# A change to a kernel

A Trainium2 kernel in raw Bass. Each change is traced through the code before it is run; then its result is given, and at the end why.

## The inputs

From the reference program:

~~~python
D_MODEL = 2048
BATCH = 1
SEQ = 256
DEPTH = 1
DEC_BATCH = 8
DEC_SEQ = 1
PAST_LEN = 2048
PAGE_SIZE = 128
RET_HEADS = 8
RET_DK = 128
RET_DV = 256
RET_QK = RET_HEADS * RET_DK
RET_V = RET_HEADS * RET_DV
RET_CHUNK = 128
ROPE_BASE = 10000.0
HG_HEADS = 8
HG_DK = 128
HG_DV = 128
HG_K = HG_HEADS * HG_DK
HG_V = HG_HEADS * HG_DV
HG_CHUNK = 16
D_FF = -(-8 * D_MODEL // (3 * 256)) * 256
EPS = 1e-6
IN_SIZES = [RET_QK, RET_QK, RET_V, RET_V, HG_K, HG_K, HG_V, HG_V, D_MODEL, D_MODEL]
IN_TOTAL = int(sum(IN_SIZES))
IN_OFFSETS = [int(o) for o in np.cumsum(IN_SIZES)[:-1]]
kernel_name = 'hybrid_retnet_hgrn2_step'
_drawn_inputs = setup_inputs
def setup_inputs(seed: int = 0) -> dict:
    key = jax.random.key(seed)
    ks = jax.random.split(key, 16)
    f32 = jnp.float32
    nrm = lambda k, shape, s: (jax.random.normal(k, shape, f32) * s)
    return {
        'x_prompt': nrm(ks[0], (BATCH, SEQ, D_MODEL), 1.0),
        'x_sample': nrm(ks[1], (DEC_BATCH, DEC_SEQ, D_MODEL), 1.0),
        'state_ret': nrm(ks[2], (DEPTH, DEC_BATCH, RET_HEADS, RET_DK, RET_DV), 0.5),
        'state_hgrn': nrm(ks[3], (DEPTH, DEC_BATCH, HG_HEADS, HG_DK, HG_DV), 0.5),
        'w_in': nrm(ks[4], (DEPTH, D_MODEL, IN_TOTAL), D_MODEL ** -0.5),
        'w_ret_out': nrm(ks[5], (DEPTH, RET_V, D_MODEL), RET_V ** -0.5),
        'w_hgrn_out': nrm(ks[6], (DEPTH, HG_V, D_MODEL), HG_V ** -0.5),
        'w_out': nrm(ks[7], (DEPTH, D_MODEL, D_MODEL), D_MODEL ** -0.5),
        'norm_mix': 1.0 + nrm(ks[8], (DEPTH, D_MODEL), 0.02),
        'norm_ffn': 1.0 + nrm(ks[9], (DEPTH, D_MODEL), 0.02),
        'hgrn_norm': 1.0 + nrm(ks[10], (DEPTH, HG_DV), 0.02),
        'hgrn_lb_logits': nrm(ks[11], (DEPTH + 1, HG_K), 0.5),
        'w_ffn_in': nrm(ks[12], (DEPTH, D_MODEL, 2 * D_FF), D_MODEL ** -0.5),
        'w_ffn_out': nrm(ks[13], (DEPTH, D_FF, D_MODEL), D_FF ** -0.5),
        'norm_final': 1.0 + nrm(ks[14], (D_MODEL,), 0.02),
    }
def setup_inputs(seed=0):
    import zlib
    import numpy as np
    out = dict(_drawn_inputs(seed))
    spreads = {}
    factors = {'norm_ffn': 4.061, 'hgrn_norm': 7.63, 'norm_final': 2.783}
    for name, (base, spread) in spreads.items():
        noise = np.random.default_rng([zlib.crc32(name.encode()), seed]).standard_normal(out[name].shape)
        drawn = base * np.exp(spread * noise) if base else spread * noise
        out[name] = __import__('jax').numpy.asarray(drawn.astype(out[name].dtype))
    for name, factor in factors.items():
        out[name] = (out[name] * factor).astype(out[name].dtype)
    return out
~~~

## The kernel

This version passes the check below. Parts that the changes do not touch are left out, as marked.

~~~python
from contextlib import ExitStack
import concourse.bass as bass
from concourse import mybir
ALU = mybir.AluOpType
ACT = mybir.ActivationFunctionType
F32 = mybir.dt.float32
F32R = mybir.dt.float32r
I32 = mybir.dt.int32
AX = mybir.AxisListType
P = 128
D = 2048
KT = D // P
NP = 256
NS = 8
T = NP + NS
H = 8
DK = 128
RV = 256
HV = 128
FF = 5632
FT = FF // P
EPS = 1e-6
NLEV = 7
RQ, RK, RVO, RG = 0, 1024, 2048, 4096
HQ, HF, HI, HG = 6144, 7168, 8192, 9216
GA, GB = 10240, 12288
RING = 4
CK = 4
WARM = 12
SLOT = 264
LINE = 256
HEAD_CHUNKS, MERGE_CHUNKS, PAIR_CHUNKS, IN_CHUNKS, OUT_CHUNKS = 20, 14, 4, 8, 11
C_MERGE = H * HEAD_CHUNKS
C_WOUT = C_MERGE + 8 * MERGE_CHUNKS
C_FIN = C_WOUT + 8 * PAIR_CHUNKS
C_FOUT = C_FIN + (FT // 2) * IN_CHUNKS
C_END = C_FOUT + 8 * OUT_CHUNKS
A_MERGE, B_MERGE = 3 * H, 2 * H
A_WOUT, B_WOUT = A_MERGE + 8, B_MERGE + 8
A_FIN, B_FIN = A_WOUT + 4, B_WOUT + 4
A_FOUT, B_FOUT = A_FIN + FT // 2, B_FIN + FT // 2
# ... lines 42 to 44 left out
K_ROPE = 0
K_MASK = K_ROPE + 4 * T
K_CARRY = K_MASK + H * P
K_LEVEL = K_CARRY + H * P
K_IDENT = K_LEVEL + NLEV * P
K_KDEC = K_IDENT + 2 * P
K_GAMMA = K_KDEC + 2 * H
K_SIZE = K_GAMMA + H
K_PIECES = (K_MASK, K_MASK + 3 * NP, K_MASK + 6 * NP, K_SIZE)
H_PHASE, RO_PHASE, HO_PHASE, M_PHASE, H2_PHASE, HID_PHASE = 192, 192, 192, 192, 192, 32
DVE_STORES = [(0, 2), (2, 2), (4, 2), (6, 2), (8, 1), (9, 1)]
POOL_STORES = [(10, 1), (11, 2), (13, 2), (15, 1)]
RES0 = 19
V_MIX, V_FFN, V_FINAL, V_HG, V_LB = 0, KT, 2 * KT, 3 * KT, 3 * KT + 1
V_SIZE = V_LB + 2 * H
def halves(ap, s):
    v = ap.rearrange("p (b two s) -> p b two s", two=2, s=s)
    return v[:, :, 0, :], v[:, :, 1, :]
def build(nc, consts, vectors, xT, w_in, w_ret, w_hg, w_out, w_fin, w_fout, s_ret, s_hg,
          yT, ret_p, hg_p, ret_s, hg_s):
    with ExitStack() as ctx:
        def sem(name):
            return ctx.enter_context(nc.semaphore(name))
        def alloc(stack, name, shape, dt=F32):
            return stack.enter_context(nc.sbuf_tensor(name, shape, dt))
        def at_phase(stack, name, shape, phase, dt=F32):
            gap = (phase - -(-nc.sbuf_base // 32) * 32) % LINE
            if gap:
                alloc(stack, f"{name}_gap", [P, gap // 4])
            return alloc(stack, name, shape, dt)
        def ring(name, dt=F32):
            slots = at_phase(ctx, name, [P, RING, CK, SLOT], 0, dt)
            return [slots[:, s, :, 0:256] for s in range(RING)]
        raw, hi, lo = ring("raw"), ring("hi", F32R), ring("lo", F32R)
        ones = alloc(ctx, "ones", [P, P])
        head_mean = alloc(ctx, "head_mean", [P, 2, 64])
        vec = alloc(ctx, "vec", [P, V_SIZE])
        rms_inv = alloc(ctx, "rms_inv", [P, T])
        epsilon = alloc(ctx, "epsilon", [P, 1])
        table_load = alloc(ctx, "table_load", [P, 2])
        early = ExitStack()
        h_hi = at_phase(early, "h_hi", [P, KT, T], H_PHASE, F32R)
        h_lo = at_phase(early, "h_lo", [P, KT, T], H_PHASE, F32R)
        ret_o = alloc(early, "ret_o", [P, 2 * H, T])
        hg_o = alloc(early, "hg_o", [P, H, T])
        heads = ExitStack()
        cst = alloc(heads, "cst", [P, K_SIZE])
        lb = alloc(heads, "lb", [P, H])
        omlb = alloc(heads, "omlb", [P, H])
        lb_tmp = alloc(heads, "lb_tmp", [P, 4, H])
        q_only = alloc(heads, "q_only", [P, 2, NS * 16 + 1])
        hq_only = alloc(heads, "hq_only", [P, 2, NS * 16 + 1])
        norm_tmp = ExitStack()
        x_in = alloc(norm_tmp, "x_in", [P, KT, T])
        x_sq = alloc(norm_tmp, "x_sq", [P, KT, T])
        norm_tmp.close()
        forget = alloc(heads, "forget", [P, T])
        hkey = alloc(heads, "hkey", [P, T])
        hkey_back = alloc(heads, "hkey_back", [P, P])
        hval_back = alloc(heads, "hval_back", [P, P])
        hquery = alloc(heads, "hquery", [P, T])
        hig = alloc(heads, "hig", [P, 2, T])
# ... lines 107 to 155 left out
        ro_hi = at_phase(merge, "ro_hi", [P, 2 * H, T], RO_PHASE, F32R)
        ro_lo = at_phase(merge, "ro_lo", [P, 2 * H, T], RO_PHASE, F32R)
        ho_hi = at_phase(merge, "ho_hi", [P, H, T], HO_PHASE, F32R)
        ho_lo = at_phase(merge, "ho_lo", [P, H, T], HO_PHASE, F32R)
        m_hi = at_phase(merge, "m_hi", [P, KT, T], M_PHASE, F32R)
        m_lo = at_phase(merge, "m_lo", [P, KT, T], M_PHASE, F32R)
        merge.close()
        early.close()
        late = ExitStack()
        x2 = alloc(late, "x2", [P, KT, T])
        sq = alloc(late, "sq", [P, 2, T])
        sq_sum = alloc(late, "sq_sum", [P, 2, T])
        gate_sig = alloc(late, "gate_sig", [P, 2, T])
        gate = alloc(late, "gate", [P, 2, T])
        gate_up = alloc(late, "gate_up", [P, 2, T])
        h2_f = alloc(late, "h2_f", [P, 2, T])
        h2_hi = at_phase(late, "h2_hi", [P, KT, T], H2_PHASE, F32R)
        h2_lo = at_phase(late, "h2_lo", [P, KT, T], H2_PHASE, F32R)
        hid_hi = at_phase(late, "hid_hi", [P, FT, T], HID_PHASE, F32R)
        hid_lo = at_phase(late, "hid_lo", [P, FT, T], HID_PHASE, F32R)
        late.close()
        c_rope = cst[:, K_ROPE:K_ROPE + 4 * T].rearrange("p (a c t) -> p a c t", a=2, c=2)
        c_ident = cst[:, K_IDENT:K_IDENT + P]
        c_level = cst[:, K_LEVEL:K_LEVEL + NLEV * P].bitcast(I32).rearrange("p (l b j) -> p l b j", l=NLEV, b=2)
        c_diag = cst[:, K_IDENT:K_IDENT + 2 * P].rearrange("p (b n) -> p b n", b=2)
        c_kdec = cst[:, K_KDEC:K_KDEC + 2 * H].rearrange("p (b h) -> p b h", b=2)
        def psum(name, banks):
            return ctx.enter_context(nc.psum_tensor(name, [P, banks, 512], F32))
        pA = psum("pA", 2)
        pB = psum("pB", 2)
        p4 = psum("p4", 1)
        p56 = psum("p56", 2)
        p7 = psum("p7", 1)
        pC = [p56[:, 0, 0:T], p56[:, 1, 0:T]]
        pD = [p4[:, 0, 0:T], p7[:, 0, 0:T]]
        pair_a = [pA[:, 0, 0:T], pA[:, 1, 0:T]]
        pair_b = [pB[:, 0, 0:T], pB[:, 1, 0:T]]
        raw_full = [sem(f"raw_full{i}") for i in range(RING)]
        raw_half = [sem(f"raw_half{i}") for i in range(RING)]
        hi_done = sem("hi_done")
        split_done = sem("split_done")
        chunk_used = sem("chunk_used")
        a_free, b_free = sem("a_free"), sem("b_free")
# ... lines 199 to 205 left out
        sumsq_done = sem("sumsq_done")
        std_done = sem("std_done")
        inv_done = sem("inv_done")
# ... lines 209 to 228 left out
        sample_outputs = sem("sample_outputs")
        outputs_squared = sem("outputs_squared")
        squares_summed = sem("squares_summed")
        o_root_inverted, o_inv_done = sem("o_root_inverted"), sem("o_inv_done")
        normed = sem("normed")
        state_in_ret, state_in_hg = sem("state_in_ret"), sem("state_in_hg")
        state_out = sem("state_out")
        prompt_out_ret, prompt_out_hg = sem("prompt_out_ret"), sem("prompt_out_hg")
        o_hi_done, o_split = sem("o_hi_done"), sem("o_split")
        ga_done, gb_done = sem("ga_done"), sem("gb_done")
        m_step = sem("m_step")
        m_hi_done, m_done = sem("m_hi_done"), sem("m_done")
        c_free, d_free = sem("c_free"), sem("d_free")
        x_again = sem("x_again")
        res_step = sem("res_step")
        h2_scaled, h2_hi_done, h2_done = sem("h2_scaled"), sem("h2_hi_done"), sem("h2_done")
        gate_sig_done = sem("gate_sig_done")
        gate_step = sem("gate_step")
        hid_hi_done, hid_done = sem("hid_hi_done"), sem("hid_done")
        y_gain = sem("y_gain")
        y_scaled, y_out = sem("y_scaled"), sem("y_out")
        inv_copied, y_scaled_by_pool = sem("inv_copied"), sem("y_scaled_by_pool")
        first_tile = sem("first_tile")
        ret_mid_full, ret_mid_done = sem("ret_mid_full"), sem("ret_mid_done")
        hg_mid_full, hg_mid_done = sem("hg_mid_full"), sem("hg_mid_done")
        hg_end_full, hg_end_done = sem("hg_end_full"), sem("hg_end_done")
        carried = sem("carried")
        x_first, first_raw = sem("x_first"), [sem(f"first_raw{i}") for i in range(3)]
        v_dram = nc.dram_tensor("v_rows", [H, NS, RV], F32, kind="Internal").ap()
        hv_dram = nc.dram_tensor("hv_rows", [H, NS, HV], F32, kind="Internal").ap()
        def rows(w):
            return w.rearrange("(c k p) n -> c p k n", k=CK, p=P)
        v_in, v_ret, v_hg, v_out = rows(w_in), rows(w_ret), rows(w_hg), rows(w_out)
        v_fin, v_fout = rows(w_fin), rows(w_fout)
        def half(i, first, col, t):
            return v_in[i][:, :, first + 1024 * t:][:, :, bass.ds(col, 128)]
        def stage_of(i, first):
            if first and 13 <= i <= 17:
                return (None, 13, 14, 15, 16)[i - 13]
            return i
        block = ctx.enter_context(nc.Block())
        @block.sync
        def _(sp):
            sp.sem_inc(prompt_out_ret, 16)
            sp.sem_inc(prompt_out_hg, 16)
            sp.sem_inc(state_out, 32)
            def load_x(i):
                sp.dma_start(x_in[:, 4 * i:4 * i + 4, :], xT[:, 4 * i:4 * i + 4, :]).then_inc(x_in_full[i], 16)
            def load(k, c, src):
                sp.wait_ge(split_done, c + 1)
                sp.dma_start(raw[k % RING], src).then_inc(raw_full[k % RING], 16)
            def load_halves(k, c, first, col, i=None):
                s, i = k % RING, k % 4 if i is None else i
                sp.wait_ge(split_done, c + 1)
                sp.dma_start(raw[s][:, :, 0:128], half(i, first, col, 0)).then_inc(raw_full[s], 16)
                sp.dma_start(raw[s][:, :, 128:256], half(i, first, col, 1)).then_inc(raw_half[s], 16)
            def columns(k, c, view, n, col, first=0):
                for i in range(n):
                    load(k + i, c + i, view[i][:, :, first:][:, :, bass.ds(col, 256)])
            def load_ret_states(h, part):
                if part == 0:
                    sp.wait_ge(state_out, h * 32 + 32)
                two = slice(2 * part, 2 * part + 2)
                sp.dma_start(S_ret[:, two, :], s_ret[two, bass.ds(h, 1), :, :].rearrange("b h d e -> d (b h) e")
                             ).then_inc(state_in_ret, 16)
            def load_hg_states(h, part):
                two = slice(2 * part, 2 * part + 2)
                sp.dma_start(S_hg[:, two, :], s_hg[two, bass.ds(h, 1), :, :].rearrange("b h d e -> d (b h) e")
                             ).then_inc(state_in_hg, 16)
            def load_consts(first, last, done):
                sp.dma_start(cst[:, first:last], consts[:, first:last]).then_inc(done, 16)
# ... lines 300 to 347 left out
            with sp.Fori(0, 4) as it:
                for u in range(2):
                    columns(4 * u, it * 8 + (C_WOUT + 4 * u), v_out, 4, it * 512, 256 * u)
                    if u == 0:
                        sp.wait_ge(chunk_used, C_WOUT + RING)
                        sp.dma_start(x2[:, bass.ds(it * 4, 4), :], xT[:, bass.ds(it * 4, 4), :]).then_inc(x_again, 16)
            with sp.Fori(0, FT // 2) as j:
                columns(0, j * 8 + C_FIN, v_fin, 4, j * 256)
# ... lines 356 to 364 left out
        def _(act):
            copy = nc.scalar.copy
            fn = nc.scalar.activation
            def split_hi(k, c, n, halves_in=None):
                for i in range(n):
                    s = (k + i) % RING
                    act.wait_ge(raw_full[s], 16 * ((c + i) // RING + 1) if isinstance(c, int)
                                else (c + i - s) * 4 + 16)
                    if halves_in is not None:
                        act.wait_ge(raw_half[s], halves_in)
                    act.wait_ge(chunk_used, c + (i + 1))
                    copy(hi[s], raw[s]).then_inc(hi_done, 1)
# ... lines 377 to 382 left out
            def square(i):
                fn(x_sq[:, 4 * i:4 * i + 4, :], x_in[:, 4 * i:4 * i + 4, :], ACT.Square).then_inc(x_squared, 1)
            def gained_tile_hi(k):
                return fn(h_hi[:, k, :], x_in[:, k, :], ACT.Copy, scale=vec[:, V_MIX + k:V_MIX + k + 1])
            def gained_hi(i):
                act.wait_ge(x_in_full[i], 16)
                for k in range(4 * i, 4 * i + 4):
                    last = gained_tile_hi(k)
                last.then_inc(h_hi_done, 1)
# ... lines 392 to 409 left out
            def rms_root(n):
                act.wait_ge(sumsq_done, n)
                fn(rms_inv[:], p4[:, 0, 0:T], ACT.Sqrt, bias=epsilon[:], scale=1.0 / D).then_inc(std_done, 1)
            def tail(i, h):
                if i == 0:
                    act.wait_ge(sample_outputs, h * 2)
                    fn(o_sq[:, 0:2, :], oT[:], ACT.Square).then_inc(outputs_squared, 1)
                    fn(o_sq[:, 2, :], ohT[:], ACT.Square).then_inc(outputs_squared, 1)
                elif i == 2:
                    act.wait_ge(p56_full, h * N56 + (SS2 + 1 - N56))
                    fn(o_root[:], p56[:, 0, 0:T], ACT.Sqrt, bias=epsilon[:]).then_inc(p56_free, 1)
            def spread_norms(h):
                act.wait_ge(o_root_inverted, h)
                for n in range(2):
                    for part in (slice(0, 64), slice(64, 128)):
                        copy(o_inv[part, n, :], o_root[64 * n:64 * n + 64, :]).then_inc(o_inv_done, 1)
            def gate_sigmoids(h):
                act.wait_ge(a_free, h * 3 + 2)
                fn(hq_sig[:], hqf[:, 0, :], ACT.Sigmoid).then_inc(hqf_sig, 1)
                fn(z_sig[:], hqf[:, 1, :], ACT.Sigmoid).then_inc(hqf_sig, 1)
                fn(z_nsig[:], hqf[:, 1, :], ACT.Sigmoid, scale=-1.0).then_inc(hqf_sig, 1)
            def head(h, first=False):
                c = h * HEAD_CHUNKS
                for i in range(HEAD_CHUNKS):
# ... lines 434 to 471 left out
                    if i == (12 if first else 9):
                        if first:
                            act.wait_ge(cst_in, 48)
                        act.wait_ge(state_in_ret, h * 64 + 64)
                        fn(S_ret[:], S_ret[:], ACT.Copy, scale=cst[:, bass.ds(h + K_GAMMA, 1)]).then_inc(ret_scaled, 1)
                    elif i == (17 if first else 10):
                        act.wait_ge(state_in_hg, h * 64 + 64)
# ... lines 479 to 483 left out
                    elif i == 7:
                        act.wait_ge(chunk_used, c + (8 + RING))
                        copy(qk_raw[:], pB[:, :, 0:T]).then_inc(qk_copied, 1)
                        copy(qk_swap[0:64], pB[64:128, :, 0:T]).then_inc(qk_copied, 1)
                        copy(qk_swap[64:128], pB[0:64, :, 0:T]).then_inc(b_free, 1)
                    elif step == 15:
                        act.wait_ge(b_free, h * 2 + 3)
                        copy(hval_back[:], hig[:, 0, P:NP][:, ::-1]).then_inc(hval_turned, 1)
                        fn(hg_sig[:], hig[:, 1, :], ACT.Sigmoid).then_inc(hg_sig_done, 1)
                        act.wait_ge(normed, h * 4 + 4)
                        act.wait_ge(p4_full, h * N4 + (OR1 + 1))
                        copy(oT[:, :, 0:NP], p4[:, 0, :].rearrange("p (e n) -> p e n", e=2)).then_inc(p4_free, 1)
                        act.wait_ge(p7_free, h * N7 + (SF1 + 2))
                        act.dma_start(hv_dram[bass.ds(h, 1)].rearrange("h b e -> (h b) e"), hv_row[0:NS]
# ... lines 498 to 500 left out
                    elif step == 16:
                        act.wait_ge(p7_full, h * N7 + (TI2 + 1))
                        copy(hval_nat[:], p7[:, 0, 0:256].rearrange("p (b e) -> p b e", b=2))
                        copy(kbar_nat[:], p7[:, 0, 256:512].rearrange("p (b e) -> p b e", b=2)).then_inc(p7_free, 1)
                        act.wait_ge(hv_row_out, h * 16 + 16)
                        act.dma_start(hv_all[:], hv_dram[bass.ds(h, 1)].broadcast_to([P, NS, HV])).then_inc(hv_all_in, 16)
                    elif step == 14:
                        act.wait_ge(ret_mid_full, h + 1)
                        copy(S_mid[:], pA[:, 0, 0:RV]).then_inc(ret_mid_done, 1)
                        act.wait_ge(v_row_out, h * 16 + 16)
                        act.dma_start(v_all[:], v_dram[bass.ds(h, 1)].broadcast_to([P, NS, RV])).then_inc(v_all_in, 16)
                    elif i == 18:
                        act.wait_ge(hg_mid_full, h + 1)
                        copy(hg_mid[:], pB[:, 0, 0:HV]).then_inc(hg_mid_done, 1)
                    if i == 18:
                        act.wait_ge(ret_updated, h + 1)
                        act.dma_start(ret_s[:, bass.ds(h, 1), :, :].rearrange("b h d e -> d (b h) e"), S_ret[:]
                                      ).then_inc(state_out, 16)
                    elif i == 19:
                        act.wait_ge(a_free, h * 3 + 4)
                        fn(rg_sig[:], rg_gate[:], ACT.Sigmoid).then_inc(rg_sig_done, 1)
                        act.wait_ge(p4_full, h * N4 + (OH3 + 1))
                        copy(ohT[:, 0:NP], p4[:, 0, 0:NP]).then_inc(p4_free, 1)
                        act.wait_ge(hg_end_done, h + 1)
                        act.dma_start(hg_p[bass.ds(h, 1)].rearrange("h d e -> (h d) e"), hg_stage[:]
                                      ).then_inc(prompt_out_hg, 16)
                        act.wait_ge(p7_full, h * N7 + (RD3 + 1))
                        copy(o_rows[:], p7[:, 0, 0:384]).then_inc(p7_free, 1)
                        act.wait_ge(hg_updated, h + 1)
                        act.dma_start(hg_s[:, bass.ds(h, 1), :, :].rearrange("b h d e -> d (b h) e"), S_hg[:]
                                      ).then_inc(state_out, 16)
            head(0, first=True)
            with act.Fori(1, H) as h:
                head(h)
            def merge_two(it, first=False):
                for u in range(2):
                    c = it * (2 * MERGE_CHUNKS) + (C_MERGE + u * MERGE_CHUNKS)
                    for i in range(MERGE_CHUNKS):
                        split_hi(u * MERGE_CHUNKS + 4 + i, c + (4 + i), 1)
                        if first and u == 0:
# ... lines 541 to 548 left out
                            if 4 <= i < 8:
                                k = 4 * (i - 4)
                                copy(ro_hi[:, k:k + 4, :], ret_o[:, k:k + 4, :]).then_inc(o_hi_done, 1)
                            elif 8 <= i < 10:
                                k = 4 * (i - 8)
                                copy(ho_hi[:, k:k + 4, :], hg_o[:, k:k + 4, :]).then_inc(o_hi_done, 1)
                        if i == 3:
                            act.wait_ge(a_free, it * 2 + (A_MERGE + u + 2))
                            fn(ga_sig[:], ga_sig[:], ACT.Sigmoid).then_inc(ga_done, 1)
                        elif i == 7:
                            act.wait_ge(b_free, it * 2 + (B_MERGE + u + 2))
                            fn(gb_sig[:], gb_sig[:], ACT.Sigmoid).then_inc(gb_done, 1)
                    act.wait_ge(m_step, it * 4 + (2 * u + 2))
                    copy(m_hi[:, bass.ds(it * 4 + 2 * u, 2), :], m_a[:]).then_inc(m_hi_done, 1)
            merge_two(0, first=True)
            with act.Fori(1, 4) as it:
                merge_two(it)
            with act.Fori(0, 4) as it:
                for u in range(2):
                    split_hi(4 + 4 * u, it * 8 + (C_WOUT + 4 + 4 * u), 4)
                    act.wait_ge(h2_scaled, it * 2 + (u + 1))
                    copy(h2_hi[:, bass.ds(it * 4 + 2 * u, 2), :], h2_f[:]).then_inc(h2_hi_done, 1)
            def gate_pair(j, first=False):
                split_hi(4, j * 8 + (C_FIN + 4), 4)
                if first:
                    rms_root(2)
                act.wait_ge(a_free, j + (A_FIN + 2))
                fn(gate_sig[:], gate[:], ACT.Sigmoid).then_inc(gate_sig_done, 1)
                split_hi(8, j * 8 + (C_FIN + 8), 4)
                act.wait_ge(gate_step, j * 2 + 2)
                copy(hid_hi[:, bass.ds(j * 2, 2), :], gate_up[:]).then_inc(hid_hi_done, 1)
            gate_pair(0, first=True)
            with act.Fori(1, FT // 2) as j:
                gate_pair(j)
            for c in range(C_FOUT + RING, C_END):
                split_hi(c, c, 1)
            fn(table_load[:, 0:1], epsilon[:], ACT.Sqrt)
            rms_root(3)
            act.wait_ge(inv_done, 3)
            copy(p7[:, 0, 0:T], rms_inv[:]).then_inc(inv_copied, 1)
            for n, (k, size) in enumerate(POOL_STORES):
                act.wait_ge(y_scaled_by_pool, n + 1)
                act.dma_start(yT[:, k:k + size, :], x2[:, k:k + size, :]).then_inc(y_out, 16)
            act.wait_ge(y_out, 16 * (len(DVE_STORES) + len(POOL_STORES)))
        @block.gpsimd
        def _(pool):
            tt = nc.gpsimd.tensor_tensor
            pool.sem_inc(normed, 4)
            nc.gpsimd.memset(q_only[:], 0.0).then_inc(query_rows_clear, 1)
            nc.gpsimd.memset(hq_only[:], 0.0).then_inc(query_rows_clear, 1)
            for n, k in ((1, 4), (2, 8)):
                pool.wait_ge(x_squared, n + 1)
                if n == 2:
                    pool.wait_ge(squares_added, 1)
                tt(x_sq[:, 0:4, :], x_sq[:, 0:4, :], x_sq[:, k:k + 4, :], ALU.add).then_inc(squares_added, 1)
            steps = 2 + 5 * NLEV + 3
            def last_outputs(h):
                pool.wait_ge(o_inv_done, h * 4)
                tt(oT[:], oT[:], o_inv[:, 0:1, :].broadcast_to([P, 2, T]), ALU.mult).then_inc(normed, 1)
                tt(ohT[:], ohT[:], o_inv[:, 1, :], ALU.mult).then_inc(normed, 1)
                pool.wait_ge(normed, h * 4 + 2)
                tt(ret_o[:, bass.ds(h * 2 - 2, 2), :], oT[:], rg_gate[:], ALU.mult).then_inc(normed, 1)
                tt(hg_o[:, bass.ds(h - 1, 1), :].rearrange("p h t -> p (h t)"), ohT[:], hg_gate[:], ALU.mult
                   ).then_inc(normed, 1)
            def levels(h, first=False):
                count = [0]
                def step(ins):
                    count[0] += 1
                    ins.then_inc(products, 1)
                    pool.wait_ge(products, h * steps + count[0])
                pool.wait_ge(forget_done, h * 3 + 3)
                tt(q_lev[0][:].rearrange("p (b s) -> p b s", s=1), halves(hquery[:, 0:NP], 1)[1],
                   halves(forget[:, 0:NP], 1)[1], ALU.mult).then_inc(products, 1)
                nc.gpsimd.tensor_copy(run_f[:], forget[:, 0:NP]).then_inc(products, 1)
                count[0] += 2
                step(nc.gpsimd.memset(run_g[:], 1.0))
# ... lines 625 to 635 left out
                        count[0] += 1
                    tt(kl0, k0[:, 0:n], g0[:, 0:n], ALU.mult).then_inc(products, 1)
                    count[0] += 1
                    step(tt(kl1, k0[:, n:], g0[:, n:], ALU.mult))
                    step(tt(g0, g0, f1[:, :, s - 1:s].broadcast_to(shape), ALU.mult))
                    step(tt(f1, f1, f0[:, :, s - 1:s].broadcast_to(shape), ALU.mult))
                    if i == 1 and not first:
                        last_outputs(h)
                tt(q_lev[NLEV][:], hquery[:, P:NP], run_f[:, P:NP], ALU.mult).then_inc(products, 1)
                tt(kbar[:, 0:P], hkey[:, 0:P], run_g[:, 0:P], ALU.mult).then_inc(products, 1)
                count[0] += 2
                step(tt(kbar[:, P:NP][:, ::-1], hkey[:, P:NP], run_g[:, P:NP], ALU.mult))
                assert count[0] == steps
            levels(0, first=True)
            with pool.Fori(1, H) as h:
                levels(h)
            for g in range(8):
                pool.wait_ge(res_step, RES0 + 2 * g + (1 if g < 7 else 3))
                tt(x2[:, 2 * g:2 * g + 2, :], x2[:, 2 * g:2 * g + 2, :],
                   vec[:, V_FINAL + 2 * g:V_FINAL + 2 * g + 2].rearrange("p (k a) -> p k a", a=1
                   ).broadcast_to([P, 2, T]), ALU.mult).then_inc(y_gain, 1)
            pool.wait_ge(inv_done, 3)
            pool.wait_ge(y_gain, 8)
            for k, size in POOL_STORES:
                tt(x2[:, k:k + size, :], x2[:, k:k + size, :], rms_inv[:].rearrange("p (a t) -> p a t", a=1
                   ).broadcast_to([P, size, T]), ALU.mult).then_inc(y_scaled_by_pool, 1)
        @block.vector
        def _(dve):
            tt, ts = nc.vector.tensor_tensor, nc.vector.tensor_scalar
            stt = nc.vector.scalar_tensor_tensor
            def split_lo(k, c, n):
                for i in range(n):
                    s = (k + i) % RING
                    dve.wait_ge(hi_done, c + (i + 1))
                    tt(lo[s], raw[s], hi[s].bitcast(F32), ALU.subtract).then_inc(split_done, 1)
            dve.sem_inc(split_done, RING)
            nc.vector.memset(epsilon[:], EPS).then_inc(setup_done, 1)
            nc.vector.memset(ones[:], 1.0).then_inc(setup_done, 1)
            nc.vector.memset(head_mean[:, 0, :], 1.0 / RV).then_inc(setup_done, 1)
            nc.vector.memset(head_mean[:, 1, :], 1.0 / HV).then_inc(setup_done, 1)
            dve.wait_ge(vec_in, 16)
            logits = vec[:, V_LB:V_LB + 2 * H].rearrange("p (r h) -> p r h", r=2)
            tt(lb_tmp[:, 0, :], logits[:, 0, :], logits[:, 1, :], ALU.max).then_inc(lb_max, 1)
# ... lines 679 to 681 left out
            def gained_tile_lo(k):
                return stt(h_lo[:, k, :], x_in[:, k, :], vec[:, V_MIX + k:V_MIX + k + 1],
                           h_hi[:, k, :].bitcast(F32), ALU.mult, ALU.subtract)
            def gained_lo(i):
                dve.wait_ge(h_hi_done, 4 + i)
                for k in range(4 * i, 4 * i + 4):
                    last = gained_tile_lo(k)
                last.then_inc(h_done, 1)
# ... lines 690 to 707 left out
            def lower_bounds():
                dve.wait_ge(lb_exp, 1)
                tt(lb_tmp[:, 3, :], lb_tmp[:, 1, :], lb_tmp[:, 2, :], ALU.add).then_inc(lb_step, 1)
                dve.wait_ge(lb_step, 1)
                nc.vector.reciprocal(lb_tmp[:, 0, :], lb_tmp[:, 3, :]).then_inc(lb_step, 1)
                dve.wait_ge(lb_step, 2)
                tt(lb[:], lb_tmp[:, 1, :], lb_tmp[:, 0, :], ALU.mult).then_inc(lb_step, 1)
                dve.wait_ge(lb_step, 3)
                ts(omlb[:], lb[:], -1.0, 1.0, ALU.mult, ALU.add).then_inc(lb_step, 1)
            def add_squares(out, other, n):
                dve.wait_ge(x_squared, n)
                dve.wait_ge(squares_added, n - 2)
                tt(out, out, other, ALU.add).then_inc(squares_added, 1)
            def rms_reciprocal(n):
                dve.wait_ge(std_done, n)
                nc.vector.reciprocal(rms_inv[:], rms_inv[:]).then_inc(inv_done, 1)
                dve.wait_ge(inv_done, n)
            inv_pair = rms_inv[:].rearrange("p (a t) -> p a t", a=1).broadcast_to([P, 2, T])
            def place_queries(out, q):
                return nc.vector.tensor_copy(
                    out[:, :, 0:128].rearrange("p r (g j) -> p r g j", g=4)[:, :, :, 0],
                    q.rearrange("p (r g) -> p r g", r=2)).then_inc(queries_placed, 1)
            def level_psum(n):
                return p56[:, n // 4, (n % 4) * P:(n % 4) * P + P].rearrange("p (k j) -> p k j", k=2)
            def tail(i, h):
                if i == 0:
                    dve.wait_ge(p4_full, h * N4 + (TO4 + 1 - N4))
                    of_sample = p4[:, 0, 0:384].rearrange("p (e g r) -> p e r g", e=3, g=4)[:, :, 0:2]
                    nc.vector.tensor_copy(oT[:, :, NP:T].rearrange("p e (r g) -> p e r g", r=2), of_sample[:, 0:2]
                                          ).then_inc(sample_outputs, 1)
                    nc.vector.tensor_copy(ohT[:, NP:T].rearrange("p (r g) -> p r g", r=2), of_sample[:, 2]
                                          ).then_inc(sample_outputs, 1)
                    dve.wait_ge(sample_outputs, h * 2)
                    dve.sem_inc(p4_free, 1)
                    dve.wait_ge(outputs_squared, h * 2 - 1)
                    tt(o_sq[:, 0, :], o_sq[:, 0, :], o_sq[:, 1, :], ALU.add).then_inc(squares_summed, 1)
            def invert_norms(h):
                dve.wait_ge(p56_free, h * N56 + (SS2 + 2 - N56))
                nc.vector.reciprocal(o_root[:], o_root[:]).then_inc(o_root_inverted, 1)
            def forget_gates(h):
                dve.wait_ge(hqf_sig, h * 3 + 3)
                ts(forget[:], z_sig[:], omlb[:, bass.ds(h, 1)], lb[:, bass.ds(h, 1)], ALU.mult, ALU.add
                   ).then_inc(forget_done, 1)
                ts(hkey[:], z_nsig[:], omlb[:, bass.ds(h, 1)], None, ALU.mult).then_inc(forget_done, 1)
                dve.wait_ge(a_free, h * 3 + 2)
                tt(hquery[:], hqf[:, 0, :], hq_sig[:], ALU.mult).then_inc(forget_done, 1)
            def gate_parts(h, first=False):
                ts(hkey_back[:], z_nsig[:, P:NP][:, ::-1], omlb[:, bass.ds(h, 1)], None, ALU.mult).then_inc(hkey_turned, 1)
                dve.wait_ge(forget_done, h * 3 + 3)
                if first:
                    dve.wait_ge(query_rows_clear, 2)
                place_queries(hq_only, hquery[:, NP:T])
            def head(h, first=False):
                c = h * HEAD_CHUNKS
                for i in range(HEAD_CHUNKS):
# ... lines 763 to 880 left out
            def merge_two(it, first=False):
                for u in range(2):
                    c = it * (2 * MERGE_CHUNKS) + (C_MERGE + u * MERGE_CHUNKS)
                    for i in range(MERGE_CHUNKS):
# ... lines 885 to 891 left out
                        if first and u == 0:
# ... lines 893 to 895 left out
                            elif i == 3:
                                dve.wait_ge(o_inv_done, 4 * H)
                                tt(oT[:], oT[:], o_inv[:, 0:1, :].broadcast_to([P, 2, T]), ALU.mult).then_inc(normed, 1)
                                tt(ohT[:], ohT[:], o_inv[:, 1, :], ALU.mult).then_inc(normed, 1)
                                dve.wait_ge(normed, H * 4 + 1)
# ... lines 901 to 909 left out
                        if i == 11:
                            dve.wait_ge(chunk_used, c + (12 + RING))
                            dve.wait_ge(ga_done, it * 2 + (u + 1))
                            tt(m_a[:], p56[:, :, 0:T], ga_sig[:], ALU.mult).then_inc(c_free, 1)
                        elif i == 13:
                            dve.wait_ge(chunk_used, c + (14 + RING))
# ... lines 916 to 924 left out
            with dve.Fori(1, 4) as it:
                merge_two(it)
            nc.vector.memset(sq_sum[:], 0.0).then_inc(res_step, 1)
            def squares(x_pair, base):
                tt(sq[:], x_pair, x_pair, ALU.mult).then_inc(res_step, 1)
                dve.wait_ge(res_step, base + 1)
                tt(sq_sum[:], sq_sum[:], sq[:], ALU.add).then_inc(res_step, 1)
            with dve.Fori(0, 4) as it:
                for u in range(2):
# ... lines 934 to 940 left out
                    tt(h2_f[:], x_pair, vec[:, bass.ds(it * 4 + (V_FFN + 2 * u), 2)].rearrange("p (k a) -> p k a", a=1
                       ).broadcast_to([P, 2, T]), ALU.mult).then_inc(h2_scaled, 1)
                    dve.wait_ge(res_step, it * 4 + (2 * u + 1))
                    squares(x_pair, it * 4 + (2 * u + 1))
# ... lines 945 to 947 left out
            dve.wait_ge(res_step, 17)
            tt(sq_sum[:, 0, :], sq_sum[:, 0, :], sq_sum[:, 1, :], ALU.add).then_inc(res_step, 1)
            def gate_pair(j, first=False):
                split_lo(4, j * 8 + (C_FIN + 4), 4)
                if first:
                    rms_reciprocal(2)
                    nc.vector.memset(sq_sum[:], 0.0).then_inc(res_step, 1)
                dve.wait_ge(chunk_used, j * 8 + (C_FIN + 4 + RING))
                tt(gate[:], pA[:, :, 0:T], inv_pair, ALU.mult).then_inc(a_free, 1)
# ... lines 957 to 970 left out
            for g in range(8):
# ... lines 972 to 975 left out
                if g == 7:
                    for t in range(2):
                        if t == 0:
                            dve.wait_ge(first_tile, 8)
                        else:
                            dve.wait_ge(chunk_used, C_END + RING)
                        tt(x2[:, 14 + t, :], psum_pair[:, t, 0:T], x2[:, 14 + t, :], ALU.add).then_inc(free, 1)
                        dve.wait_ge(free, used + 5 + t)
                        tt(sq[:, t, :], x2[:, 14 + t, :], x2[:, 14 + t, :], ALU.mult).then_inc(res_step, 1)
                    break
                dve.wait_ge(chunk_used, C_FOUT + (g + 1) * OUT_CHUNKS + RING)
                x_pair = x2[:, 2 * g:2 * g + 2, :]
                tt(x_pair, psum_pair[:, :, 0:T], x_pair, ALU.add).then_inc(free, 1)
                dve.wait_ge(free, used + g // 2 + 2)
                tt(sq[:], x_pair, x_pair, ALU.mult).then_inc(res_step, 1)
                dve.wait_ge(res_step, RES0 + 2 * g + 1)
                tt(sq_sum[:], sq_sum[:], sq[:], ALU.add).then_inc(res_step, 1)
                if g == 6:
                    dve.wait_ge(res_step, RES0 + 14)
                    tt(sq_sum[:, 0, :], sq_sum[:, 0, :], sq_sum[:, 1, :], ALU.add).then_inc(res_step, 1)
            dve.wait_ge(std_done, 3)
            nc.vector.reciprocal(rms_inv[:], rms_inv[:]).then_inc(inv_done, 1)
            dve.wait_ge(inv_done, 3)
            dve.wait_ge(y_gain, 8)
            for n, (k, size) in enumerate(DVE_STORES):
                factor = rms_inv[:].rearrange("p (a t) -> p a t", a=1) if n == 0 else p7[:, :, 0:T]
                if n == 1:
                    dve.wait_ge(inv_copied, 1)
                tt(x2[:, k:k + size, :], x2[:, k:k + size, :], factor.broadcast_to([P, size, T]), ALU.mult
                   ).then_inc(y_scaled, 1)
        @block.tensor
        def _(pe):
            mm, transpose = nc.tensor.matmul, nc.tensor.transpose
            def use_chunk(k, c, i, n, outs, a_hi, a_lo, in_turn=False):
                s = k % RING
                pe.wait_ge(split_done, c + (RING + 1))
                for q in range(2 * CK):
                    t, j = (q // CK, q % CK) if in_turn else (q % 2, q // 2)
                    kt = CK * i + j
                    w_hi, w_lo = hi[s][:, j, t * P:t * P + P], lo[s][:, j, t * P:t * P + P]
                    mm(outs[t][:, ::-1], w_hi, a_hi[:, kt, ::-1], start=(kt == 0), stop=False)
                    mm(outs[t][:, ::-1], w_hi, a_lo[:, kt, ::-1], start=False, stop=False)
                    last = mm(outs[t][:, ::-1], w_lo, a_hi[:, kt, ::-1], start=False, stop=(kt == CK * n - 1))
                    if in_turn and q == CK - 1:
                        last.then_inc(first_tile, 1)
                last.then_inc(chunk_used, 1)
            def group(k, c, n, outs, a_hi, a_lo, ready=None, in_turn=False):
                for i in range(n):
                    if ready:
                        pe.wait_ge(ready[0], CK * (i + 1) // ready[1])
                    use_chunk(k + i, c + i, i, n, outs, a_hi, a_lo, in_turn and i == n - 1)
# ... lines 1027 to 1032 left out
            steps = 2 + 5 * NLEV + 3
            def natural(out, src, width, second=None):
                for b in range(2):
                    block = src[:, b * P:b * P + P] if second is None or b == 0 else second
                    last = transpose(out[:, b * width:b * width + 128], block, c_ident)
                return last
            def row_of(out, samples):
                return transpose(out, samples, c_ident)
# ... lines 1041 to 1055 left out
            def attend(i, h):
                if i == 13:
                    pe.wait_ge(p7_free, h * N7 + (TK0 + 1))
                    pe.wait_ge(rotated, h * 3 + 3)
                    natural(p7[:, 0, 0:256], qk[:, 1, :], 128).then_inc(p7_full, 1)
                    pe.wait_ge(p4_free, h * N4 + (SC0 + 1))
                    for b in range(2):
# ... lines 1063 to 1071 left out
                elif i == 14:
                    pe.wait_ge(p7_free, h * N7 + (TK0 + 2))
                    pe.wait_ge(p56_free, h * N56 + (TV0 + 2))
                    pe.wait_ge(a_free, h * 3 + 3)
                    mm(pA[:, 0, 0:RV], kd_nat[:, 0, :], v_nat[:, 0, :], start=True, stop=True).then_inc(ret_mid_full, 1)
                elif i == 15:
                    pe.wait_ge(p4_free, h * N4 + (OR1 + 1))
# ... lines 1079 to 1089 left out
                    pe.wait_ge(b_free, h * 2 + 3)
                    row_of(p7[0:NS, 0, 384:512], hig[:, 0, NP:T]).then_inc(p7_full, 1)
                elif i == 16:
                    pe.wait_ge(products, h * steps + steps)
# ... lines 1094 to 1096 left out
                    natural(p7[:, 0, 0:256], hig[:, 0, :], 128, second=hval_back[:])
                    natural(p7[:, 0, 256:512], kbar, 128).then_inc(p7_full, 1)
                    pe.wait_ge(p4_free, h * N4 + (R2 + 1))
                    for b in range(2):
# ... lines 1101 to 1108 left out
                elif i == 18:
                    pe.wait_ge(p7_free, h * N7 + (TI2 + 2))
                    pe.wait_ge(b_free, h * 2 + 3)
                    mm(pB[:, 0, 0:HV], kbar_nat[:, 0, :], hval_nat[:, 0, :], start=True, stop=True).then_inc(hg_mid_full, 1)
                elif i == 19:
                    pe.wait_ge(p4_free, h * N4 + (OH3 + 1))
# ... lines 1115 to 1147 left out
            def sum_x_squares():
                pe.wait_ge(squares_added, 4)
                for k in range(2):
                    last = mm(p4[:, 0, 0:T], ones[:], x_sq[:, k, :], start=(k == 0), stop=(k == 1))
                last.then_inc(sumsq_done, 1)
            def first_head():
                pe.wait_ge(a_free, 1)
# ... lines 1155 to 1170 left out
            def head(h):
                c = h * HEAD_CHUNKS
                for g, (pair, free, used) in enumerate((
                        (pair_a, a_free, h * 3 + 1), (pair_b, b_free, h * 2 + 1), (pair_a, a_free, h * 3 + 2),
                        (pair_b, b_free, h * 2 + 2), (pair_a, a_free, h * 3 + 3))):
                    pe.wait_ge(free, used)
                    if g == 1:
                        pe.wait_ge(hg_end_done, h)
                    for i in range(4):
                        use_chunk(4 * g + i, c + (4 * g + i), i, 4, pair, h_hi, h_lo)
                        tail(4 * g + i, h)
                        attend(4 * g + i, h)
            first_head()
            with pe.Fori(1, H) as h:
                head(h)
            def merge_two(it, first=False):
                for u in range(2):
                    c = it * (2 * MERGE_CHUNKS) + (C_MERGE + u * MERGE_CHUNKS)
# ... lines 1189 to 1214 left out
                group(0, it * 8 + C_WOUT, 4, pair_a, m_hi, m_lo, ready=(m_done, 2))
                pe.wait_ge(b_free, it + (B_WOUT + 1))
                group(4, it * 8 + (C_WOUT + 4), 4, pair_b, m_hi, m_lo)
            def total_squares():
                mm(p4[:, 0, 0:T], ones[:], sq_sum[:, 0, :], start=True, stop=True).then_inc(sumsq_done, 1)
            def gate_pair(j, first=False):
                pe.wait_ge(a_free, j + (A_FIN + 1))
                group(0, j * 8 + C_FIN, 4, pair_a, h2_hi, h2_lo, ready=(h2_done, 2) if first else None)
                if first:
                    pe.wait_ge(res_step, 1 + 17)
                    total_squares()
                pe.wait_ge(b_free, j + (B_FIN + 1))
                group(4, j * 8 + (C_FIN + 4), 4, pair_b, h2_hi, h2_lo)
            gate_pair(0, first=True)
            with pe.Fori(1, FT // 2) as j:
                gate_pair(j)
            for g in range(8):
                pair, free, used = ((pair_a, a_free, A_FOUT), (pair_b, b_free, B_FOUT))[g % 2]
                pe.wait_ge(free, used + g // 2 + 1)
                group(g * OUT_CHUNKS, C_FOUT + g * OUT_CHUNKS, OUT_CHUNKS, pair, hid_hi, hid_lo,
                      ready=(hid_done, 2) if g == 0 else None, in_turn=True)
            pe.wait_ge(res_step, RES0 + 15)
            mm(p4[:, 0, 0:T], ones[:], sq_sum[:, 0, :], start=True, stop=False)
            pe.wait_ge(res_step, RES0 + 16)
            mm(p4[:, 0, 0:T], ones[:], sq[:, 0, :], start=False, stop=False)
            pe.wait_ge(res_step, RES0 + 17)
            mm(p4[:, 0, 0:T], ones[:], sq[:, 1, :], start=False, stop=True).then_inc(sumsq_done, 1)
def constants(np):
    half = DK // 2
    inv_freq = (np.float32(10000.0) ** (-np.arange(half, dtype=np.float32) / np.float32(half))).astype(np.float32)
    pos = np.concatenate([np.arange(NP), np.full(NS, 2048)]).astype(np.float32)
    ang = (pos[None, :] * inv_freq[:, None]).astype(np.float32).astype(np.float64)
    cos = np.concatenate([np.cos(ang), np.cos(ang)])
    sin = np.concatenate([-np.sin(ang), np.sin(ang)])
    scale = DK ** -0.5
    rope = np.stack([cos, sin, cos * scale, sin * scale], axis=1).reshape(P, 4 * T)
    gamma = 1.0 - 2.0 ** (-5.0 - np.arange(H, dtype=np.float64))
    m, n = np.arange(P)[:, None], np.arange(P)[None, :]
    mask = np.where(n >= m, gamma[:, None, None] ** np.maximum(n - m, 0), 0.0)
    carry = gamma[:, None] ** (np.arange(P)[None, :] - (P - 1.0))
    j = np.arange(64)[None, :]
    level = []
    for i in range(NLEV):
        s = 1 << i
        n_of = (j // s) * 2 * s + s + j % s
        seen = (m // (2 * s) == n_of // (2 * s)) & (m % (2 * s) < s)
        level += [seen, seen[::-1]]
    kdec = gamma[None, None, :] ** (NP - 1 - (np.arange(2)[None, :, None] * P + np.arange(P)[:, None, None]))
    c = np.zeros((P, K_SIZE), np.float32)
    c[:, K_ROPE:K_ROPE + 4 * T] = rope
    c[:, K_MASK:K_MASK + H * P] = mask.transpose(1, 0, 2).reshape(P, H * P)
    c[:, K_CARRY:K_CARRY + H * P] = carry.reshape(1, H * P)
    c[:, K_LEVEL:K_LEVEL + NLEV * P] = np.concatenate(level, axis=1)
    c[:, K_IDENT:K_IDENT + 2 * P] = np.concatenate([np.eye(P), np.eye(P)[::-1]], axis=1)
    c[:, K_KDEC:K_KDEC + 2 * H] = kdec.reshape(P, 2 * H)
    c[:, K_GAMMA:K_GAMMA + H] = gamma[None, :]
    return c
def kernel(**inputs):
# ... lines 1273 to 1276 left out
    def tiled(v):
        return v.reshape(-1, P).T
# ... lines 1279 to 1292 left out
    aps = [nc.dram_tensor(f"in_{n}", v.shape, F32, kind="ExternalInput").ap() for n, v in arrays.items()]
    aps += [nc.dram_tensor(f"out_{n}", s, F32, kind="ExternalOutput").ap() for n, s in outs.items()]
# ... lines 1295 to 1301 left out
~~~

## The check

Each version is built for the chip and then run in the instruction-level simulator with its race detector on. The run must end, and the outputs must be finite and agree with the reference within bounds. A version can fail by a data race, a semaphore race, a deadlock, NaN or inf, wrong values, a read of memory that it has not written, or a refusal by the build. The simulator fills memory that was never written with NaN and refuses most reads of bytes that still belong to an earlier tile.

## Change 1, to the kernel above

~~~diff
--- before.py
+++ after.py
@@ -13,6 +13,7 @@
 NP = 256
 NS = 8
 T = NP + NS
+QUARTER = T // 4
 H = 8
 DK = 128
 RV = 256
@@ -82,6 +83,7 @@
         rms_inv = alloc(ctx, "rms_inv", [P, T])
         epsilon = alloc(ctx, "epsilon", [P, 1])
         table_load = alloc(ctx, "table_load", [P, 2])
+        inv_quarters = alloc(ctx, "inv_quarters", [P, QUARTER])
         early = ExitStack()
         h_hi = at_phase(early, "h_hi", [P, KT, T], H_PHASE, F32R)
         h_lo = at_phase(early, "h_lo", [P, KT, T], H_PHASE, F32R)
@@ -174,6 +176,7 @@
         hid_hi = at_phase(late, "hid_hi", [P, FT, T], HID_PHASE, F32R)
         hid_lo = at_phase(late, "hid_lo", [P, FT, T], HID_PHASE, F32R)
         late.close()
+        quarter_rows = h2_f[:].rearrange("p k t -> p (k t)")[:, 0:4 * P]
         c_rope = cst[:, K_ROPE:K_ROPE + 4 * T].rearrange("p (a c t) -> p a c t", a=2, c=2)
         c_ident = cst[:, K_IDENT:K_IDENT + P]
         c_level = cst[:, K_LEVEL:K_LEVEL + NLEV * P].bitcast(I32).rearrange("p (l b j) -> p l b j", l=NLEV, b=2)
@@ -248,6 +251,7 @@
         y_gain = sem("y_gain")
         y_scaled, y_out = sem("y_scaled"), sem("y_out")
         inv_copied, y_scaled_by_pool = sem("inv_copied"), sem("y_scaled_by_pool")
+        inv_spread, rows_set = sem("inv_spread"), sem("rows_set")
         first_tile = sem("first_tile")
         ret_mid_full, ret_mid_done = sem("ret_mid_full"), sem("ret_mid_done")
         hg_mid_full, hg_mid_done = sem("hg_mid_full"), sem("hg_mid_done")
@@ -583,9 +587,10 @@
             for c in range(C_FOUT + RING, C_END):
                 split_hi(c, c, 1)
             fn(table_load[:, 0:1], epsilon[:], ACT.Sqrt)
-            rms_root(3)
-            act.wait_ge(inv_done, 3)
-            copy(p7[:, 0, 0:T], rms_inv[:]).then_inc(inv_copied, 1)
+            act.wait_ge(sumsq_done, 3)
+            fn(inv_quarters[:], p4[:, 0, 0:QUARTER], ACT.Sqrt, bias=epsilon[:], scale=1.0 / D).then_inc(std_done, 1)
+            act.wait_ge(inv_spread, 2)
+            copy(rms_inv[:], p56[:, 0, 0:T]).then_inc(inv_copied, 1)
             for n, (k, size) in enumerate(POOL_STORES):
                 act.wait_ge(y_scaled_by_pool, n + 1)
                 act.dma_start(yT[:, k:k + size, :], x2[:, k:k + size, :]).then_inc(y_out, 16)
@@ -654,7 +659,13 @@
                 tt(x2[:, 2 * g:2 * g + 2, :], x2[:, 2 * g:2 * g + 2, :],
                    vec[:, V_FINAL + 2 * g:V_FINAL + 2 * g + 2].rearrange("p (k a) -> p k a", a=1
                    ).broadcast_to([P, 2, T]), ALU.mult).then_inc(y_gain, 1)
-            pool.wait_ge(inv_done, 3)
+                if g == 0:
+                    nc.gpsimd.memset(quarter_rows, 0.0).then_inc(rows_set, 1)
+                    pool.wait_ge(rows_set, 1)
+                    for q in range(4):
+                        nc.gpsimd.memset(quarter_rows[32 * q:32 * q + 1, P * q:P * (q + 1)], 1.0).then_inc(rows_set, 1)
+                        pool.wait_ge(rows_set, 2 + q)
+            pool.wait_ge(inv_copied, 1)
             pool.wait_ge(y_gain, 8)
             for k, size in POOL_STORES:
                 tt(x2[:, k:k + size, :], x2[:, k:k + size, :], rms_inv[:].rearrange("p (a t) -> p a t", a=1
@@ -994,14 +1005,11 @@
                     dve.wait_ge(res_step, RES0 + 14)
                     tt(sq_sum[:, 0, :], sq_sum[:, 0, :], sq_sum[:, 1, :], ALU.add).then_inc(res_step, 1)
             dve.wait_ge(std_done, 3)
-            nc.vector.reciprocal(rms_inv[:], rms_inv[:]).then_inc(inv_done, 1)
-            dve.wait_ge(inv_done, 3)
+            nc.vector.reciprocal(inv_quarters[:], inv_quarters[:]).then_inc(inv_done, 1)
             dve.wait_ge(y_gain, 8)
-            for n, (k, size) in enumerate(DVE_STORES):
-                factor = rms_inv[:].rearrange("p (a t) -> p a t", a=1) if n == 0 else p7[:, :, 0:T]
-                if n == 1:
-                    dve.wait_ge(inv_copied, 1)
-                tt(x2[:, k:k + size, :], x2[:, k:k + size, :], factor.broadcast_to([P, size, T]), ALU.mult
+            dve.wait_ge(inv_spread, 1)
+            for k, size in DVE_STORES:
+                tt(x2[:, k:k + size, :], x2[:, k:k + size, :], p7[:, :, 0:T].broadcast_to([P, size, T]), ALU.mult
                    ).then_inc(y_scaled, 1)
         @block.tensor
         def _(pe):
@@ -1233,12 +1241,26 @@
                 pe.wait_ge(free, used + g // 2 + 1)
                 group(g * OUT_CHUNKS, C_FOUT + g * OUT_CHUNKS, OUT_CHUNKS, pair, hid_hi, hid_lo,
                       ready=(hid_done, 2) if g == 0 else None, in_turn=True)
+            def quarter_sums(src, start=False, stop=False):
+                for q in range(4):
+                    last = mm(p4[32 * q:32 * q + 32, 0, 0:QUARTER], ones[:, 0:32], src[:, QUARTER * q:QUARTER * (q + 1)],
+                              start=start, stop=stop, tile_position=(0, 32 * q))
+                return last
+            def spread_quarters(out):
+                for q in range(4):
+                    last = mm(out[:, 0, QUARTER * q:QUARTER * (q + 1)], quarter_rows[:, P * q:P * (q + 1)],
+                              inv_quarters[:], start=True, stop=True)
+                return last
             pe.wait_ge(res_step, RES0 + 15)
-            mm(p4[:, 0, 0:T], ones[:], sq_sum[:, 0, :], start=True, stop=False)
+            quarter_sums(sq_sum[:, 0, :], start=True)
             pe.wait_ge(res_step, RES0 + 16)
-            mm(p4[:, 0, 0:T], ones[:], sq[:, 0, :], start=False, stop=False)
+            quarter_sums(sq[:, 0, :])
             pe.wait_ge(res_step, RES0 + 17)
-            mm(p4[:, 0, 0:T], ones[:], sq[:, 1, :], start=False, stop=True).then_inc(sumsq_done, 1)
+            quarter_sums(sq[:, 1, :], stop=True).then_inc(sumsq_done, 1)
+            pe.wait_ge(rows_set, 5)
+            pe.wait_ge(inv_done, 3)
+            spread_quarters(p7).then_inc(inv_spread, 1)
+            spread_quarters(p56).then_inc(inv_spread, 1)
 def constants(np):
     half = DK // 2
     inv_freq = (np.float32(10000.0) ** (-np.arange(half, dtype=np.float32) / np.float32(half))).astype(np.float32)
~~~

### Trace

1. Hunks in order.
   - `QUARTER = T // 4` = 66.
   - `inv_quarters` [128, 66] fp32 is allocated after `table_load`.
   - `quarter_rows` is columns 0 to 511 of `h2_f` seen as [128, 528].
   - Semaphores `inv_spread` and `rows_set` are new.
   - ACT: the root goes from `p4` into `inv_quarters`, and `rms_inv` is later copied from `p56`.
   - Pool: five memsets of `quarter_rows` after g = 0; the wait on `inv_done` becomes one on `inv_copied`.
   - DVE: the reciprocal is on `inv_quarters`, and all six store products read `p7`.
   - PE: twelve small matmuls into `p4`, then four into `p7` and four into `p56` bank 0.

2. Space. `inv_quarters` takes 264 bytes per partition. The late layout, from base 0 with 32-byte alignment: rings 50688, `ones` to 51200, `head_mean` to 51712, `vec` to 51972 (next 52000), `rms_inv` to 53056, `epsilon` and then `table_load` ending the old part at 53120.
   - `inv_quarters` brings this to 53408. `x2` ends at 70304, and six [2, 264] buffers end at 82976.
   - `h2_hi` needs phase 192. Since 82976 mod 256 = 32, the gap is 160 and it starts at 83136; `h2_lo` ends at 116928.
   - `hid_hi` needs phase 32: gap 96, start 117024, end 163488. `hid_lo`: gap 128, end 210080.
   - The Trainium skill gives about 208 KiB usable, so about 2,700 bytes remain. The old end by the same sum is 209824. The head layout has left-out allocations and cannot be summed; its `h_hi` start moves from 53184 to 53440, only 256 bytes.

3. Does the Pool memset of `quarter_rows` overtake a reader of `h2_f`? Pool first passes `wait_ge(res_step, RES0 + 1)`, value 20 for g = 0, raised by DVE's `sq` product in the output phase. `h2_f` is read by ACT's `copy(h2_hi..., h2_f[:])` and, presumably, by DVE for `h2_lo` in left-out lines. PE begins the FFN with `ready=(h2_done, 2)`, which at i = 3 demands 8. Its later `chunk_used` leads to the DVE wait that precedes `res_step` 20. The chain is ACT/DVE to PE to DVE to Pool. No printed output-phase line writes `h2_f`.

4. Are the row patterns right and ordered? The full memset raises `rows_set` to 1, and Pool waits on 1 before the next write. For q = 0, 1, 2, 3 the single partitions are 0, 32, 64, 96 and the columns are 0:128, 128:256, 256:384, 384:512. The values become 2, 3, 4, 5, each awaited. PE waits on 5, exactly the total. All 512 columns on 128 partitions are written before PE reads them, and SBUF writes by Pool are legal. These waits depend only on Pool itself, so y_gain continues to 8.

5. First matmul set. For q, `ones[:, 0:32]` is K = 128 by M = 32, the moving slice is `66q:66q+66`, and the output is partitions `32q:32q+32`, columns 0:66 of `p4`. The last slice ends at 264. `tile_position=(0, 32 * q)` agrees with the output start partition, as the tensor-engine rules require.

6. Do four `start=True` matmuls in one bank erase one another's bits? The Trainium skill's PSUM page gives the zero region as the bank times the written 32-partition quadrants, and calls groups in different quadrants independent. Here each q has its own quadrant. Round one starts, rounds two and three add `sq[:, 0]` and `sq[:, 1]`, and the last round stops. Different column tiles of one bank may write at once; no differing row tiles occur. All 128 partitions of columns 0:66 are filled.

7. Are the sums complete when ACT reads? `.then_inc(sumsq_done, 1)` sits on q = 3 of the last round. The tensor page says matmuls finish in program order, column tiles included, so that increment covers the other quadrants. The three source waits 34, 35 and 36 are retained. The earlier use of `p4`, read by `rms_root(2)`, raised `std_done` to 2, on which DVE waited before any `res_step` of this phase.

8. `inv_quarters` by hand: ACT writes every element and raises `std_done` to 3. DVE waits on 3, inverts in place and raises `inv_done` from 2 to 3. PE waits on `inv_done` 3. DVE does not read it again, so the dropped `dve.wait_ge(inv_done, 3)` protected nothing that survives. No uninitialised partition reaches the multiply by zero.

9. Spread. For q, `quarter_rows[:, 128q:128q+128]` has ones only in row 32q, so the output on all 128 partitions is `inv_quarters[32q, n]`: the inverse for token 66q + n. Columns 66q to 66q + 65 fill 0 to 263. Each matmul is its own group with `start=True`; clearing bits in the bank leaves the data of earlier quarters intact, and columns do not overlap. One output is 66 fp32, inside a bank. Stationary and moving are both fp32.

10. Are `p7` and `p56` idle when PE writes them? Both served the merge; the printed `p56` read raises `c_free`, and later DVE work precedes `inv_done` 3. ACT reads precede `std_done` 3, hence also PE's wait. The DVE's first `p7` product waits on `inv_spread` 1 while PE may be writing `p56`: those are distinct PSUM tensors and banks. ACT's `p56` read waits on `inv_spread` 2. One engine raises this semaphore, on matmuls finishing in order, so 1 can only mean that `p7` is full.

11. `rms_inv` is overwritten by ACT. Its last DVE readers, `inv_pair` in the FFN, precede DVE's later reciprocal and thus `inv_spread`. Pool reads it only after `inv_copied` 1. Pool no longer needs `inv_done`, because that copy is downstream of it.

12. Store products: DVE waits on `y_gain` 8 and `inv_spread` 1. `p7[:, :, 0:T]` is [128, 1, 264], broadcast to [128, 2 or 1, 264]; there is one PSUM input and one SBUF input, which is allowed. `DVE_STORES` covers tiles 0 to 9 and `POOL_STORES` 10 to 15, with six and four increments as earlier.

13. Deadlock scan of the tail: PE sums, ACT root, DVE reciprocal, PE spread, then DVE products and ACT copy, then Pool products and ACT stores. `rows_set` is raised long before, and the chain has no backward wait.

14. Forecast: no fault follows from the printed lines. The riskiest new access is PE's read of `quarter_rows` laid over `h2_f`; `pe.wait_ge(rows_set, 5)` closes the read side and Pool's `res_step` 20 the write side. Remaining doubt is the builder's treatment of fp32 column tiles and the unsummed head layout. A pass is expected.

Verdict before the run: it passes the check (chance of passing: 88 in 100).

### Result

The version passed the check. It also gave the right result on a Trainium2 chip.

## Why change 1 passed

A near version failed with a data race:

~~~text
PsumBankConflict: PSUM bank conflict (core 0): PE WRITE(p7) and the earlier PE WRITE(p7) both use PSUM bank 7, partitions 0-31, and nothing orders them: the earlier instruction is PE instruction #14124 and engine PE is only synchronized with PE instructions through #14123. PSUM collision: two Tensor Engine matmuls from different row tiles (stationary operands at SBUF partitions 0 and 32, tiling mode 32x128) write the same PSUM bank quadrant (partitions 0-127 and 0-127) without ordering. The PE array runs different row tiles of one tiling mode concurrently; on trn2 this is NRT error 1004 (PSUM_COLLISION) at 4 or more fp32 columns per matmul and silently wrong sums at 1-2 columns.
[cut]
~~~

From that version to this one (the hunks that bear on the fault; one other is left out):

~~~diff
--- before.py
+++ after.py
@@ -177,4 +177,5 @@
         hid_lo = at_phase(late, "hid_lo", [P, FT, T], HID_PHASE, F32R)
         late.close()
+        quarter_rows = h2_f[:].rearrange("p k t -> p (k t)")[:, 0:4 * P]
         c_rope = cst[:, K_ROPE:K_ROPE + 4 * T].rearrange("p (a c t) -> p a c t", a=2, c=2)
         c_ident = cst[:, K_IDENT:K_IDENT + P]
@@ -658,4 +660,10 @@
                    vec[:, V_FINAL + 2 * g:V_FINAL + 2 * g + 2].rearrange("p (k a) -> p k a", a=1
                    ).broadcast_to([P, 2, T]), ALU.mult).then_inc(y_gain, 1)
+                if g == 0:
+                    nc.gpsimd.memset(quarter_rows, 0.0).then_inc(rows_set, 1)
+                    pool.wait_ge(rows_set, 1)
+                    for q in range(4):
+                        nc.gpsimd.memset(quarter_rows[32 * q:32 * q + 1, P * q:P * (q + 1)], 1.0).then_inc(rows_set, 1)
+                        pool.wait_ge(rows_set, 2 + q)
             pool.wait_ge(inv_copied, 1)
             pool.wait_ge(y_gain, 8)
@@ -1241,6 +1249,6 @@
             def spread_quarters(out):
                 for q in range(4):
-                    last = mm(out[:, 0, QUARTER * q:QUARTER * (q + 1)], ones[32 * q:32 * q + 1, :],
-                              inv_quarters[32 * q:32 * q + 1, :], start=True, stop=True, tile_position=(32 * q, 0))
+                    last = mm(out[:, 0, QUARTER * q:QUARTER * (q + 1)], quarter_rows[:, P * q:P * (q + 1)],
+                              inv_quarters[:], start=True, stop=True)
                 return last
             pe.wait_ge(res_step, RES0 + 15)
@@ -1250,4 +1258,5 @@
             pe.wait_ge(res_step, RES0 + 17)
             quarter_sums(sq[:, 1, :], stop=True).then_inc(sumsq_done, 1)
+            pe.wait_ge(rows_set, 5)
             pe.wait_ge(inv_done, 3)
             spread_quarters(p7).then_inc(inv_spread, 1)
~~~

The riskiest place is `spread_quarters`: four matmuls put 66-column slices into one PSUM bank, `p7` and then bank 0 of `p56`, with no wait between them.

In the near version each call took one partition, `ones[32 * q:32 * q + 1, :]`, with `tile_position=(32 * q, 0)`. The calls therefore ran in different row tiles and wrote partitions 0-127 of one bank. The message says so: stationary operands at partitions 0 and 32, mode 32x128, bank 7. The pair is likely q = 0 and q = 1 of `spread_quarters(p7)`. Disjoint columns do not help; the PSUM page and the message both say that row tiles must not write one bank at once.

Here `quarter_rows[:, P * q:P * (q + 1)]` with `inv_quarters[:]` contracts over all 128 partitions, so all four calls use the same rows of the array and run in turn. Selection comes from data: the memsets leave ones only in row 32q. That needs `pe.wait_ge(rows_set, 5)`, and finite values on every row, which `quarter_sums` supplies by filling four quadrants of `p4`. Those sums use `tile_position=(0, 32 * q)`, column tiles on different quadrants, which the PSUM page allows.

The trace in hindsight. The forecast was right. The recounted figures stand: 210080 bytes with about 2,700 left, `res_step` 20, `rows_set` 5, slices ending at 264.

Steps 8 and 9 decide the values. The real risk was weighed only in step 6 for `p4` ("no differing row tiles occur"). Step 9 asked about columns and cleared bits in `p7`, but did not ask which row tile each matmul runs in; the full 128-partition operands answer it.

Step 3 rested partly on the unprinted DVE read of `h2_f`, and step 10 on unprinted merge uses of `p7`. The pass settles for this run the doubts of step 14: fp32 column tiles were accepted, and the head layout fits.

To carry over. When a change issues several small matmuls into one PSUM bank, check whether their operands start in different row tiles: disjoint output columns do not make that safe. Column tiles on different quadrants, or operands over all 128 partitions, avoid the clash.
